# A change to a kernel

A Trainium2 kernel in Tile. Each change is traced through the code before it is run; then its result is given, and at the end why.

## The inputs

From the reference program:

~~~python
D_MODEL = 1024
BATCH = 1
SEQ = 1024
DEPTH = 1
CHUNK = 64
D_MIX = D_MODEL
LRU_WIDTH = D_MIX // 4
LRU_HEADS = 4
LRU_HEAD_DIM = LRU_WIDTH // LRU_HEADS
CONV_WIDTH = 4
LRU_C = 8.0
FOX_WIDTH = D_MIX // 2
FOX_HEAD_DIM = 64
FOX_HEADS = FOX_WIDTH // FOX_HEAD_DIM
Q_BLOCK = 128
RWKV_WIDTH = D_MIX - LRU_WIDTH - FOX_WIDTH
RWKV_HEAD_DIM = 64
RWKV_HEADS = RWKV_WIDTH // RWKV_HEAD_DIM
DECAY_RANK = 32
AAA_RANK = 32
GATE_RANK = 64
N_GROUPS = 4
EXPERTS_PER_GROUP = 4
N_EXPERTS = N_GROUPS * EXPERTS_PER_GROUP
TOP_K = 2
D_EXPERT = 256
NORM_EPS = 1e-6
GN_EPS = 64e-5
LRU_COLS = 2 * LRU_WIDTH
FOX_COLS = 3 * FOX_WIDTH + FOX_HEADS
RWKV_COLS = 3 * RWKV_WIDTH + DECAY_RANK + AAA_RANK + GATE_RANK
D_IN = LRU_COLS + FOX_COLS + RWKV_COLS
kernel_name = 'hybrid_rglru_fox_rwkv7_hiermoe'
~~~

## The kernel

This version passes the check below. Parts that the changes do not touch are left out, as marked.

~~~python
import math
from contextlib import ExitStack
import numpy as np
import concourse.bass as bass
import concourse.tile as tile
from concourse import mybir
from concourse._compat import with_exitstack
F32 = mybir.dt.float32
F16 = mybir.dt.float16
BF16 = mybir.dt.bfloat16
I32 = mybir.dt.int32
AF = mybir.ActivationFunctionType
ALU = mybir.AluOpType
AX = mybir.AxisListType
PSUM = bass.MemoryType.PSUM
DRAM = bass.MemoryType.DRAM
IOA = bass.IndirectOffsetOnAxis
P = 128
S = 1024
D = 1024
NT = S // P
NK = D // P
CH = 64
NCH = S // CH
NE = 16
CAP = 192
EPS = 1e-6
GN_EPS = 64e-5
EXPW = math.exp(-0.5)
WS = 256.0
LS = 64.0
NQ = 7
W3 = 1.6
W2 = 1.0
FMC = (((7, 0),), ((7, 1),), ((6, 0),), ((6, 1), (0, 0)), ((5, 0),), ((5, 1), (1, 0)), ((4, 0),), ((4, 1), (2, 0)), ((3, 0),))
FMT = ((2,), (5,), (2, 5), (1, 4, 6), (1, 3, 5, 7), (0, 1, 3, 5, 6))
NPS = ((0, 0, 0),)
PBO = 2
FSM = False
WC = 0.75
WT = (31.0, 28.0)
FX = (11.0, 0.5, 1e9)
W0 = 2.0
W1 = 3.0
PSPL = True
PLO = True
HPO = 3000
NEW = 6
MTI = 2
SQV = (1, 3, 5, 7)
HFO = (0,)
MK = (4, 7)
WEX = {0: 0}
LOP = 0
NEST = 5
GOE = 2
PF = 3
GB = 2
OB = 2
TSC = {0: (4, 5), 1: (6, 7), 3: (8,), 4: (9, 10), 5: (11,), 7: (12,), 8: (13, 14), 9: (15,)}
OSC = 4.0
PSH = 12.0 * math.log(2.0)
PV = {}
_c = 0
for _n, _w in (("mu", 7), ("w0", 2), ("a0", 2), ("kk", 2), ("ka", 2), ("rk", 2), ("lng", 2), ("lnb", 2),
               ("cw", 8), ("cb", 2), ("ba", 2), ("bx", 2), ("lam", 2), ("lg", 2), ("fg", 4), ("g1", 8)):
    PV[_n] = _c
    _c += _w
NPV = _c
BR = {}
# ... lines 71 to 74 left out
NBR = _c
CF = {}
# ... lines 77 to 82 left out
NCF = _c
NC0 = CF["mq"][0]
@with_exitstack
def hybrid_layer(ctx: ExitStack, tc: tile.TileContext, d, out, dbg=None, stop=99):
    nc = tc.nc
    V, A, G, PE = nc.vector, nc.scalar, nc.gpsimd, nc.tensor
    cnt = [0]
    def T(pool, shape, dt, tag, bufs=None):
        cnt[0] += 1
        kw = {} if bufs is None else {"bufs": bufs}
        return pool.tile(shape, dt, tag=tag, name=f"{tag}_{cnt[0]}", **kw)
    def pool(name, side=None, bufs=1, **kw):
        return tc.tile_pool(name=name, bufs=bufs, side=side, reuse_waits="tile", **kw)
    def dump(name, ap):
        if dbg is not None and name in dbg:
            nc.sync.dma_start(dbg[name], ap)
    cms = {}
    def opn(name, side=None):
        cms[name] = pool(name, side)
        return cms[name].__enter__()
    def cls(*names):
        for n in names:
            cms.pop(n).__exit__(None, None, None)
    def opnp(name, side=None):
        cms[name] = tc.tile_pool(name=name, bufs=1, space=PSUM, reuse_waits="tile", side=side)
        return cms[name].__enter__()
    pc = ctx.enter_context(pool("pc"))
    py = opn("py")
    psA = opnp("psA", "right")
    psH = opnp("psH")
    pd = ctx.enter_context(tc.tile_pool(name="pd", bufs=1, space=DRAM))
    def PA():
        return T(psA, [P, 1024], F32, "pa", bufs=2)
    def PB():
        return T(fst["psB"], [P, 512], F32, "pb", bufs=4)
    cf = T(pc, [P, NC0], F32, "cf")
    nc.sync.dma_start(cf[:, 0:P], d["cf"][:, 0:P])
    xts = [None] * NT
    wsts = {}
    pw = opn("pw")
    ph = opn("ph")
    pa4 = opn("pa4")
    hT = [T(ph, [P, 2, NK, 512], F16, f"h{k}") for k in range(2)]
    px = opn("px", "right")
    def wload(src):
        st = T(pw, [P, NK, P], F32, "wst", bufs=3)
        nc.sync.dma_start(st, src)
        return st
    pv = T(pc, [P, NPV], F32, "pv")
    for t in range(NT):
        xts[t] = T(px, [P, D], F32, f"xt{t}")
        nc.sync.dma_start(xts[t], d["x"][t * P:(t + 1) * P, :])
        if t == 1:
            nc.sync.dma_start(pv, d["pv"])
        if t == 5:
            wsts[0] = wload(d["wt"][0])
    wsts[1] = wload(d["wt"][1])
    nc.sync.dma_start(cf[:, P:NC0], d["cf"][:, P:NC0])
    mqk = T(px, [P, 2 * P], F32, "mqk")
    nc.sync.dma_start(mqk, d["cf"][:, NC0:NC0 + 2 * P])
    def C(n):
        return cf[:, CF[n][0]:CF[n][1]]
    def vec(n, i=0):
        return pv[:, PV[n] + i:PV[n] + i + 1]
    ident = C("id")
    brow = T(pc, [P, NBR - 1024], F32, "brow")
    nc.sync.dma_start(brow, d["br"][:, 1024:NBR].partition_broadcast(P))
    def B(n):
        return brow[:, BR[n][0] - 1024:BR[n][1] - 1024]
    lrf = T(px, [P, 3, 256], F32, "lrf")
    nc.sync.dma_start(lrf, d["lrw"])
    lrw = T(pc, [P, 4, 256], F16, "lrw")
    A.activation(lrw[:, 0:3], lrf, AF.Copy, scale=WS)
    V.scalar_tensor_tensor(lrw[32:64, 0:2], lrf[32:64, 0:2], WS, lrw[32:64, 0:2], op0=ALU.mult, op1=ALU.subtract)
    V.scalar_tensor_tensor(lrw[64:128, 3], lrf[64:128, 2], WS, lrw[64:128, 2], op0=ALU.mult, op1=ALU.subtract)
    wab = T(pc, [P, 2, 128], F32, "wab")
    nc.sync.dma_start(wab, d["wab"])
# ... lines 160 to 173 left out
    G.memset(epsb[:, 0:1], EPS)
    G.memset(epsb[:, 1:2], EPS * WS * WS)
    G.memset(epsb[:, 2:3], GN_EPS)
    G.memset(epsb[:, 3:4], 0.0)
    A.activation(epsb[:, 3:4], epsb[:, 3:4], AF.Sqrt)
    omu = T(pc, [P, 7], F32, "omu")
    mu2 = T(pc, [P, 7], F32, "mu2")
    muv = pv[:, PV["mu"]:PV["mu"] + 7]
    V.tensor_scalar(omu, muv, -1.0 / WS, 1.0 / WS, op0=ALU.mult, op1=ALU.add)
    V.tensor_scalar(mu2, muv, 1.0 / WS, None, op0=ALU.mult)
    oka = T(pc, [P, 2], F32, "oka")
    V.tensor_scalar(oka, pv[:, PV["ka"]:PV["ka"] + 2], -1.0, 1.0, op0=ALU.mult, op1=ALU.add)
    yT = [None] * NK
    def split(src, hi, lo, scale=1.0, pool=False):
        if pool:
            G.tensor_scalar(src, src, scale, None, op0=ALU.mult)
            A.copy(hi, src)
            G.tensor_tensor(lo, src, hi, op=ALU.subtract)
        else:
            A.activation(hi, src, AF.Copy, scale=scale)
            V.scalar_tensor_tensor(lo, src, scale, hi, op0=ALU.mult, op1=ALU.subtract)
    def inv_sqrt(dst, src, scale, bias, tmp):
        A.activation(tmp, src, AF.Sqrt, scale=scale, bias=bias)
        V.reciprocal(dst, tmp)
    def softplus(dst, u, n, pl, pin=False):
        au = T(pl, [P, n], F32, "sp_a")
        V.tensor_scalar(au, u, -1.0, None, op0=ALU.mult)
        V.tensor_tensor(au, au, u, op=ALU.max)
        e = T(pl, [P, n], F32, "sp_e")
        ex_ = A.activation(e, au, AF.Exp, scale=-1.0)
        if pin:
            tc.keep_in_program_order(ex_)
        den = T(pl, [P, n], F32, "sp_d")
        V.tensor_scalar(den, e, 2.0, None, op0=ALU.add)
        V.reciprocal(den, den)
        z = T(pl, [P, n], F32, "sp_z")
        V.tensor_tensor(z, e, den, op=ALU.mult)
        z2 = T(pl, [P, n], F32, "sp_z2")
        V.tensor_tensor(z2, z, z, op=ALU.mult)
# ... lines 213 to 217 left out
        V.tensor_tensor(acc, acc, z, op=ALU.mult)
        V.tensor_scalar(den, u, 0.0, None, op0=ALU.max)
        V.tensor_tensor(dst, den, acc, op=ALU.add)
    ss = T(px, [P, NT], F32, "ss1")
    rs = T(px, [P, NT], F32, "rs1")
    for q in range(4):
        dgs = []
        for t in (2 * q, 2 * q + 1):
            xn = T(px, [P, D], F32, "xn", bufs=2)
            if t in SQV:
                V.scalar_tensor_tensor(xn, xts[t], 1.0, xts[t], op0=ALU.mult, op1=ALU.mult, accum_out=ss[:, t:t + 1])
            else:
                A.activation(xn, xts[t], AF.Square, accum_out=ss[:, t:t + 1])
            tm = T(px, [P, 1], F32, "rt", bufs=2)
# ... lines 232 to 235 left out
        for k2 in range(4):
# ... lines 237 to 240 left out
                    PE.matmul(ps[:, j * 256 + i * P:j * 256 + (i + 1) * P], xts[2 * q + i][:, k * P:(k + 1) * P], dgs[i],
                              start=True, stop=True)
            for j in range(2):
                k = 2 * k2 + j
                tl = slice((q % 2) * 256, (q % 2) * 256 + 256)
                A.activation(hT[q // 2][:, 0, k, tl], ps[:, j * 256:(j + 1) * 256], AF.Copy, scale=vec("g1", k))
                V.scalar_tensor_tensor(hT[q // 2][:, 1, k, tl], ps[:, j * 256:(j + 1) * 256], vec("g1", k),
                                       hT[q // 2][:, 0, k, tl], op0=ALU.mult, op1=ALU.subtract)
    cls("px", "psH")
    psR = opnp("psR")
    cws = T(pa4, [P, 8], F32, "cws")
    V.tensor_scalar(cws, pv[:, PV["cw"]:PV["cw"] + 8], 1.0 / WS, None, op0=ALU.mult)
    lu = T(pa4, [P, 2], F32, "lu")
    V.tensor_scalar(lu, pv[:, PV["lam"]:PV["lam"] + 2], -1.0, None, op0=ALU.mult)
    spl = T(pa4, [P, 2], F32, "spl")
    softplus(spl, lu, 2, pa4, True)
    p8 = T(pa4, [P, 2], F32, "p8")
    V.tensor_scalar(p8, spl, 8.0, None, op0=ALU.mult)
    m8 = T(pa4, [P, 2], F32, "m8")
    V.tensor_scalar(m8, spl, -8.0, None, op0=ALU.mult)
    def inproj_T(i, mids={}):
        st = wsts.pop(i) if i in wsts else wload(d["wt"][i])
        w = T(pw, [P, 2, NK, P], F16, "w16", bufs=2)
        split(st, w[:, 0], w[:, 1], WS)
        ps = PA()
        for hfs in ((0,), (1,)) if i in HFO else ((0, 1),):
            for k in range(NK):
                if k in mids:
                    yield from mids[k]()
                for wi, hi in ((0, 0), (0, 1), (1, 0)):
                    for hf in hfs:
                        PE.matmul(ps[:, hf * 512:(hf + 1) * 512], w[:, wi, k, :], hT[hf][:, hi, k, :],
                                  start=(k == 0 and wi == 0 and hi == 0), stop=(k == NK - 1 and wi == 1))
                        yield 0.213
        return ps
    def shifted(ps, i, dst):
        A.activation(dst, ps, AF.Copy, scale=omu[:, i:i + 1])
        V.scalar_tensor_tensor(dst[:, 1:], ps[:, 0:S - 1], mu2[:, i:i + 1], dst[:, 1:], op0=ALU.mult, op1=ALU.add)
    pr = opn("pr", "right")
    def RA():
        return T(psR, [P, 1024], F32, "ra", bufs=1)
    def RB():
        return T(psR, [P, 512], F32, "rb", bufs=2)
    def Q(shape=None, dt=F32, bufs=NQ):
        return T(pr, shape or [P, S], dt, "q4", bufs=bufs)
    kri = T(pr, [P, NCH, 3, CH], F32, "kri")
    G.tensor_copy(kri[0:64, :, 1, :], ident[0:64, 0:64].unsqueeze(1).to_broadcast([64, NCH, CH]))
    G.tensor_copy(kri[64:128, :, 2, :], ident[64:128, 64:128].unsqueeze(1).to_broadcast([64, NCH, CH]))
    zbd = [T(pr, [P, 2, CH], F32, f"zbd{i}") for i in range(2)]
    ls = T(pr, [P, 3, S], F16, "ls")
    def mm2(ps, lhsT, rhs_t, lo, hi):
        for hf in range(2):
            PE.matmul(ps[:, hf * 512:(hf + 1) * 512], lhsT, rhs_t[lo:hi, hf * 512:(hf + 1) * 512], start=True, stop=True)
    def c3(ap):
        return ap.rearrange("p (c t) -> p c t", c=NCH)
    def low_rank():
        ps = yield from inproj_T(0)
        lr = Q()
        shifted(ps, 0, lr)
        A.activation(lr[0:32], lr[0:32], AF.Tanh)
        A.activation(lr[64:128], lr[64:128], AF.Sigmoid)
        for j, (a, b, c) in enumerate(((0, 32, 64), (32, 64, 64), (64, 128, 0))):
            A.activation(ls[a:b, j], lr[a:b], AF.Copy, scale=LS)
            V.scalar_tensor_tensor(ls[c:c + b - a, j], lr[a:b], LS, ls[a:b, j], op0=ALU.mult, op1=ALU.subtract)
        V.tensor_copy(ls[32:64, 0], ls[0:32, 0])
        V.tensor_copy(ls[0:32, 1], ls[32:64, 1])
    def in_k(ct, res, mids={}):
        kt_ = T(pr, [P, S], F32, "kraw")
        ps = yield from inproj_T(1 + 3 * ct, mids)
        shifted(ps, 1 + 3 * ct, kt_)
        res[ct] = [kt_, None, None]
    def in_r(ct, res, mids={}):
        rt_ = T(pr, [P, S], F32, "rraw")
        ps = yield from inproj_T(2 + 3 * ct, mids)
        shifted(ps, 2 + 3 * ct, rt_)
        res[ct][1] = rt_
    def in_v(ct, res, mids={}):
        vt_ = T(pr, [P, CH + S], F32, "vt")
        G.memset(vt_[:, 0:CH], 0.0)
        ps = yield from inproj_T(3 + 3 * ct, mids)
        shifted(ps, 3 + 3 * ct, vt_[:, CH:])
        res[ct][2] = vt_
    def rwkv(ct, res):
        cs = slice(ct * P, (ct + 1) * P)
        kt_ = res[0]
        kk = Q()
        A.activation(kk, kt_, AF.Copy, scale=vec("kk", ct))
        sq = Q()
        A.activation(sq, kk, AF.Square)
# ... lines 330 to 336 left out
        rnb = sq
        A.copy(rnb.rearrange("p (a b) -> p a b", b=64), rn.unsqueeze(2).to_broadcast([P, 16, 64]))
        yield W0
        ps = RA()
        mm2(ps, lrw[0:96, 0, cs], ls[:, 0], 0, 96)
        sg = Q()
        A.activation(sg, ps, AF.Sigmoid, bias=vec("w0", ct), scale=1.0 / (LS * WS))
        cum = Q()
        V.tensor_tensor_scan(cum, smask.rearrange("p c t -> p (c t)"), sg, 0.0, op0=ALU.mult, op1=ALU.add)
        yield W2
        ps = RA()
        mm2(ps, lrw[0:96, 1, cs], ls[:, 1], 0, 96)
        at = Q()
        A.activation(at, ps, AF.Sigmoid, bias=vec("a0", ct), scale=1.0 / (LS * WS))
        gin = sg
        A.activation(gin, cum, AF.Exp, scale=-EXPW)
        gl = T(pr, [P, NCH], F32, "gl")
        G.tensor_copy(gl, c3(gin)[:, :, CH - 1])
        ginv = cum
        A.activation(ginv, cum, AF.Exp, scale=EXPW)
        yield 1.6
        ps = RA()
        for t in range(NT):
            PE.transpose(ps[:, t * P:(t + 1) * P], rnb[:, t * P:(t + 1) * P], ident)
        V.tensor_tensor(kk, kk, ps, op=ALU.mult)
# ... lines 362 to 365 left out
        V.tensor_tensor(kk, kk, at, op=ALU.mult)
        for i in range(2):
            V.tensor_tensor(bk[i][:, :, 0, :], c3(kk)[:, 8 * i:8 * i + 8], c3(ginv)[:, 8 * i:8 * i + 8], op=ALU.mult)
        A.activation(at, at, AF.Identity, scale=vec("ka", ct), bias=oka[:, ct:ct + 1])
        V.tensor_tensor(kt_, kt_, at, op=ALU.mult)
        for i in range(2):
# ... lines 372 to 412 left out
        ps = RA()
# ... lines 414 to 438 left out
        ps = RA()
# ... lines 440 to 443 left out
        ps = RA()
# ... lines 445 to 449 left out
        on = uv
# ... lines 451 to 455 left out
        def norm4(g):
            g4 = slice(4 * g, 4 * g + 4)
            V.tensor_reduce(st[:, 0, g4], og[:, g4], axis=AX.X, op=ALU.add)
            A.activation(st[:, 1, g4], st[:, 0, g4], AF.Copy, scale=-1.0 / CH)
            V.tensor_tensor(og[:, g4], og[:, g4], st[:, 1, g4].unsqueeze(2).to_broadcast([P, 4, CH]), op=ALU.add)
            A.activation(osq, og[:, g4], AF.Square)
            V.tensor_reduce(st[:, 0, g4], osq, axis=AX.X, op=ALU.add)
            inv_sqrt(st[:, 2, g4], st[:, 0, g4], 1.0 / CH, epsb[:, 2:3], st[:, 1, g4])
            o8 = slice(4 * (g % 2), 4 * (g % 2) + 4)
            G.memset(on[g // 2][0:64, o8, 0], 0.0)
            G.memset(on[g // 2][64:128, o8, 1], 0.0)
            for h in range(2):
                os_ = slice(64 - 64 * h, 128 - 64 * h)
                V.tensor_tensor(on[g // 2][os_, o8, h, :], og[os_, g4], st[os_, 2, g4].unsqueeze(2).to_broadcast([64, 4, CH]),
                                op=ALU.mult)
        def out4(g):
            for c in range(4 * g, 4 * g + 4):
                PE.matmul(yps[:, c * CH:(c + 1) * CH], on[c // 8][:, c % 8].rearrange("p h v -> p (h v)"), C("si"),
                          start=True, stop=True)
        yield 1.5
        for c in range(NCH):
# ... lines 477 to 501 left out
            for h in range(2):
                os_ = slice(64 - 64 * h, 128 - 64 * h)
                A.copy(og[os_, c, :], p3[os_, h * CH:(h + 1) * CH])
            if c % 4 == 3:
                norm4(c // 4)
            if c % 4 == 2 and c > 4:
                out4(c // 4 - 1)
        gps = [RB(), RB()]
        yield 6.0
        out4(3)
        yr = Q()
        for i in range(2):
            hs_ = slice(512 * i, 512 * i + 512)
            A.activation(yr[:, hs_], yps[:, hs_], AF.Identity, scale=vec("lng", ct), bias=vec("lnb", ct))
        V.tensor_tensor(yr, yr, bv, op=ALU.add)
        y = T(py, [P, 2, S], F16, f"y{6 + ct}")
        for i in range(2):
            hs_ = slice(512 * i, 512 * i + 512)
            PE.matmul(gps[i], lrw[:, 2, cs], ls[:, 2, hs_], start=True, stop=False)
            PE.matmul(gps[i], lrw[64:128, 3, cs], ls[64:128, 2, hs_], start=False, stop=True)
            V.scalar_tensor_tensor(yr[:, hs_], gps[i], 1.0 / (LS * WS), yr[:, hs_], op0=ALU.mult, op1=ALU.mult)
        yT[6 + ct] = y
        split(yr, y[:, 0], y[:, 1])
    NL = 6
    def L():
        return T(pa4, [P, S], F32, "a4", bufs=NL)
    xcs, gis, rs_, ges, hss = {}, {}, {}, {}, {}
    def lru_x(ct):
        ps = yield from inproj_T(7 + ct)
        raw = rs_[ct] = L()
        A.copy(raw, ps)
        xc = xcs[ct] = L()
        A.activation(xc, raw, AF.Identity, scale=cws[:, 6 + ct:7 + ct], bias=vec("cb", ct))
        for j in range(3):
            sh = 3 - j
            V.scalar_tensor_tensor(xc[:, sh:], raw[:, 0:S - sh], cws[:, 2 * j + ct:2 * j + ct + 1], xc[:, sh:],
                                   op0=ALU.mult, op1=ALU.add)
    def gate_a(ct):
        ps = PA()
        mm2(ps, wab[:, ct], xcs[ct], 0, P)
        A.activation(rs_[ct], ps, AF.Sigmoid, bias=vec("ba", ct))
        yield 1.7
    def gate_b(ct):
        ps = PA()
        mm2(ps, wxb[:, ct], xcs[ct], 0, P)
        gi = gis[ct] = L()
        A.activation(gi, ps, AF.Sigmoid, bias=vec("bx", ct))
        lru_scan(ct)
        yield 1.7
    def lru_scan(ct):
        xc, r, gi = xcs[ct], rs_[ct], gis[ct]
        V.tensor_tensor(gi, gi, xc, op=ALU.mult)
        tau = xc
        A.activation(tau, r, AF.Tanh, scale=p8[:, ct:ct + 1])
        A.activation(r, r, AF.Exp, scale=m8[:, ct:ct + 1])
        a2 = L()
        A.activation(a2, r, AF.Square)
        V.scalar_tensor_tensor(tau, a2, 1.0, tau, op0=ALU.add, op1=ALU.mult)
        A.activation(tau, tau, AF.Sqrt)
        V.tensor_tensor(gi, gi, tau, op=ALU.mult)
        hss[ct] = a2
        V.tensor_tensor_scan(a2, r, gi, 0.0, op0=ALU.mult, op1=ALU.add)
    def lru_out(ct):
        ps = yield from inproj_T(9 + ct)
        r = rs_[ct]
        A.activation(r, ps, AF.Gelu_apprx_tanh, scale=1.0 / WS)
        V.tensor_tensor(hss[ct], hss[ct], r, op=ALU.mult)
    lrs = T(pa4, [P, NT], F32, "lrs")
    ltm = T(pa4, [P, NT], F32, "ltm")
    lst = {}
    def lru_norm():
        sqs = []
        for ct in range(2):
            sq = L()
            A.activation(sq, hss[ct], AF.Square)
            sqs.append(sq)
        G.tensor_tensor(sqs[0], sqs[0], sqs[1], op=ALU.add)
        yield 0.01
        lst["sqs"] = sqs
    def lru_norm1():
        sqs = lst["sqs"]
        pn = PB()
        for t in range(NT):
            PE.matmul(pn[:, t:t + 1], sqs[0][:, t * P:(t + 1) * P], C("ones")[:, 0:1], start=True, stop=True)
        inv_sqrt(lrs, pn[:, 0:NT], 1.0 / 256, epsb[:, 0:1], ltm)
        rb = sqs[0]
        A.copy(rb.rearrange("p (t c) -> p t c", t=NT), lrs.unsqueeze(2).to_broadcast([P, NT, P]))
        yield 2.0
    def lru_norm2():
        rb = lst["sqs"][0]
        for hf in range(2):
            ps = PB()
            for t in range(4):
                PE.transpose(ps[:, t * P:(t + 1) * P], rb[:, (4 * hf + t) * P:(4 * hf + t + 1) * P], ident)
            for ct in range(2):
                V.tensor_tensor(hss[ct][:, hf * 512:(hf + 1) * 512], hss[ct][:, hf * 512:(hf + 1) * 512], ps, op=ALU.mult)
        for ct in range(2):
            y = T(py, [P, 2, S], F16, f"y{ct}")
            yT[ct] = y
            A.activation(y[:, 0], hss[ct], AF.Copy, scale=vec("lg", ct))
            V.scalar_tensor_tensor(y[:, 1], hss[ct], vec("lg", ct), y[:, 0], op0=ALU.mult, op1=ALU.subtract)
        yield 0.9
    qd = T(pd, [S, 8, P], F16, "qd")
# ... lines 605 to 609 left out
    V.tensor_scalar(gqk, gqk, 0.125, None, op0=ALU.mult)
    bia = T(pc, [P, NT, 8], F32, "bia")
    def attn_proj(which, hh, mids={}):
        w = T(pw, [P, 2, NK, 256], F16, "w16", bufs=2)
        for i in range(2):
            st = wload(d["wq"][3 * hh + which][:, :, i * P:(i + 1) * P])
            split(st, w[:, 0, :, i * P:(i + 1) * P], w[:, 1, :, i * P:(i + 1) * P], WS, PSPL and (which, hh, i) not in NPS)
        for tq in range(4):
            ps = PB()
            for ti in range(2):
                t = 2 * tq + ti
                if t in mids:
                    yield from mids[t]()
                for k in range(NK):
                    for hi, wi in ((0, 0), (0, 1), (1, 0)):
                        PE.matmul(ps[:, ti * 256:(ti + 1) * 256], hT[t // 4][:, hi, k, (t % 4) * P:(t % 4) * P + P],
                                  w[:, wi, k], start=(k == 0 and hi == 0 and wi == 0), stop=(k == NK - 1 and hi == 1))
                        yield 0.107
            p3 = ps.rearrange("p (n v) -> p n v", v=64)
            ns = slice(8 * (tq % 2), 8 * (tq % 2) + 8)
            rows = slice(512 * (tq // 2), 512 * (tq // 2) + 512)
            if which == 2:
                if tq % 2 == 0:
                    v1 = T(pa4, [P, 16, 129], F16, "a4", bufs=NL)
                    G.memset(v1[:, :, 64:65], 1.0)
                A.activation(v1[:, ns, 0:64], p3, AF.Copy, scale=1.0 / WS)
                V.scalar_tensor_tensor(v1[:, ns, 65:129], p3, 1.0 / WS, v1[:, ns, 0:64], op0=ALU.mult, op1=ALU.subtract)
                if tq % 2:
                    nc.sync.dma_start(vd[rows, 4 * hh:4 * hh + 4].rearrange("(t p) h c -> p t (h c)", p=P),
                                      v1.rearrange("p (t h) c -> p t (h c)", t=4))
                continue
            if tq % 2 == 0:
                sq = L()
                s3 = sq.rearrange("p (n v) -> p n v", v=64)
                dst = T(pa4, [P, 16, 2, 64], F16, "a4", bufs=NL)
            A.activation(s3[:, ns].rearrange("p n v -> p (n v)"), ps, AF.Square)
            qss = T(pa4, [P, 3, 8], F32, "qss", bufs=2)
            V.tensor_reduce(qss[:, 0], s3[:, ns], axis=AX.X, op=ALU.add)
            inv_sqrt(qss[:, 2], qss[:, 0], 1.0 / 64, epsb[:, 1:2], qss[:, 1])
# ... lines 649 to 661 left out
    fst = {}
    def forget1():
# ... lines 664 to 668 left out
        for t in range(NT):
            for k in range(NK):
                for hi, wi in ((0, 0), (0, 1), (1, 0)):
                    PE.matmul(pf_[:, t * 8:t * 8 + 8], hT[t // 4][:, hi, k, (t % 4) * P:(t % 4) * P + P], wf16[:, wi, k],
                              start=(k == 0 and hi == 0 and wi == 0), stop=(k == NK - 1 and hi == 1))
        u = T(pa4, [P, 64], F32, "fu")
        V.scalar_tensor_tensor(u.rearrange("p (t h) -> p t h", h=8), pf_[:, 0:64].rearrange("p (t h) -> p t h", h=8),
                               -1.0 / WS, B("fb").unsqueeze(1).to_broadcast([P, NT, 8]), op0=ALU.mult, op1=ALU.subtract)
        spf = T(pa4, [P, 64], F32, "spf")
        softplus(spf, u, 64, pa4)
        fst["spf"] = spf
        yield 4.0
    def forget2():
        spf = fst["spf"]
        ps = PB()
        PE.matmul(ps[:, 0:64], C("ones"), spf, start=True, stop=True)
        PE.matmul(ps[:, 64:128], C("tri"), spf, start=True, stop=True)
        ex = T(pa4, [P, 64], F32, "ex")
        G.memset(ex[:, 0:8], 0.0)
        for t in range(1, NT):
            V.tensor_tensor(ex[:, 8 * t:8 * t + 8], ex[:, 8 * t - 8:8 * t], ps[:, 8 * t - 8:8 * t], op=ALU.add)
        ncq = T(pa4, [P, NT, 8], F32, "ncq")
        V.tensor_tensor(ncq.rearrange("p t h -> p (t h)"), ps[:, 64:128], ex, op=ALU.add)
        V.tensor_scalar(bia, ncq, PSH, None, op0=ALU.add)
        cst = T(pa4, [P, NT, 8, 2], F16, "cst")
        V.tensor_scalar(cst[:, :, :, 0], ncq, 1.0 / 64, None, op0=ALU.mult)
        V.scalar_tensor_tensor(cst[:, :, :, 1], ncq, 1.0 / 64, cst[:, :, :, 0], op0=ALU.mult, op1=ALU.subtract)
        fst["cst"] = cst
        yield 0.2
    def forget3():
        cst = fst["cst"]
        pst = PB().bitcast(F16)[:, 0:S]
        for t in range(NT):
            PE.transpose(pst[0:16, t * P:(t + 1) * P], cst[:, t].rearrange("p h r -> p (h r)"), id16)
        crow = T(pa4, [16, S], F16, "crow")
        V.tensor_copy(crow, pst[0:16, :])
        nc.sync.dma_start(crd, crow)
        yield 0.5
    ins, nxt = {}, {}
    wo = [None] * 4
    def wload_o(i):
        w = wo[i] = T(pw, [P, 2, 2, D], F16, "w16", bufs=2)
        for j in range(2):
            st = T(pw, [P, D], F32, "wst", bufs=3)
            nc.sync.dma_start(st, d["wo"][i][:, j])
            split(st, w[:, 0, j], w[:, 1, j], WS)
    mxs = {}
    def fload0():
        qk = fst["qk"] = T(pa4, [P, 2, S], F16, "a4", bufs=NL)
        mxs[0] = T(pa4, [P, 2, NT], F32, "mx0")
        nc.sync.dma_start(qk[:, 0], qd[:, 0, :], transpose=True)
        nc.sync.dma_start(qk[:, 1], kd.rearrange("s h c -> s (h c)")[:, 64:192], transpose=True)
        nc.sync.dma_start(qk[64:68, 0], d["qr"][0])
        nc.sync.dma_start(qk[64:66, 1], crd[0:2, :])
        nc.sync.dma_start(qk[66:68, 1], d["qr"][1, 2:4])
        yield 0.01
    def fmax0(*cs):
        q0, k0 = fst["qk"][:, 0], fst["qk"][:, 1]
        ps, o = PB(), 0
        for qt, i in cs:
            s0, s1 = 512 * i, min((qt + 1) * P, 512 * i + 512)
            n = s1 - s0
            dg = s1 == (qt + 1) * P
            PE.matmul(ps[:, o:o + n], q0[0:68, qt * P:(qt + 1) * P], k0[0:68, s0:s1], start=True, stop=not dg)
            if dg:
                PE.matmul(ps[:, o + n - P:o + n], idb, mqb, start=False, stop=True)
            V.tensor_reduce(mxs[0][:, i, qt:qt + 1], ps[:, o:o + n], axis=AX.X, op=ALU.max)
            o += n
        yield 0.213 * o / 512
    def wo_first():
        wload_o(0)
        yield 0.01
    def dense():
        yield from low_rank()
        yield from in_k(0, ins)
        yield from in_r(0, ins)
        yield from in_v(0, ins)
        yield from lru_x(0)
        yield from lru_x(1)
        ga = [{MK[0]: lambda c=c: gate_a(c), MK[1]: lambda c=c: gate_b(c)} for c in range(2)]
        yield from in_k(1, nxt, ga[0])
        yield from in_r(1, nxt, ga[1])
        yield from lru_out(0)
        yield from lru_out(1)
        yield from in_v(1, nxt)
        ins[1] = nxt[1]
        yield from lru_norm()
        cls("psA")
        fst["psB"] = opnp("psB", "right")
        for _ in range(PBO):
            PB()
        fm = [lambda c=c: fmax0(*c) for c in FMC]
        seq = [lru_norm1, lru_norm2, forget1, forget2, forget3, fload0] + fm + [wo_first]
        i = 0
        for j, (a, b) in enumerate(((0, 0), (1, 0), (2, 0), (0, 1), (1, 1), (2, 1))):
            m = {}
            for t in FMT[j]:
                m[t] = seq[i]
                i += 1
            yield from attn_proj(a, b, m)
        fst["post"] = seq[i:]
        wload_o(3)
    with tc.manual_schedule(engines={mybir.EngineType.PE}):
        dn = dense()
        def dfill(t):
            while t > 0:
                c = next(dn, None)
                if c is None:
                    return
                t -= c
        for ct in range(2):
            while ct not in ins:
                dfill(0.1)
            rw = rwkv(ct, ins[ct])
            dfill(W1)
            while True:
# ... lines 785 to 788 left out
                dfill(w)
    cls("psR", "pr")
    pf = opn("pf", "right")
    psF = opnp("psF")
    def FB(tag, dt=F32, bufs=1):
        t = T(psF if tag in ("s", "ob") else psM, [P, 512], F32, tag, bufs=bufs)
        return t if dt == F32 else t.bitcast(dt)
    KPL = (0, 2, 4, 6, 8, 10)
    KHV = (3, 7)
    KHP = ()
    MAXO = (0, 1, 2, 3, 4, 5, 6, 7)
    MXO, SHA, SHB, PRI = -2, 7, 9, 2
    LAG, FST = 3, 1
    FIL = (2, 2, 2, 2, 2, 2, 2, 2, 2, 2, 2, 2)
    NSB, NM, NO, NOP = 2, 2, 2, 2
    ops_, obs, pvs = {}, {}, {}
    def vload(i, j):
        nc.sync.dma_start(vst[i][j].rearrange("p t h c -> p t (h c)"),
                            vd[512 * i:512 * i + 512, 4 * j:4 * j + 4].rearrange("(t p) h c -> p t (h c)", p=P))
    def fox_pre(h, first=False):
        q3, k1, k2, ql, kh = (T(pf, [P, S], F16, n, bufs=b) for n, b in (("q3", 3), ("k1", 3), ("k2", 2), ("ql", 2), ("kh", 3)))
        sm = nc.scalar if first and FSM else nc.sync
        nc.sync.dma_start(q3, qd[:, h, :], transpose=True)
        nc.sync.dma_start(kh, kd[:, h, :], transpose=True)
# ... lines 813 to 824 left out
    def fox_max(h, qt, tag="m", nb=NM):
        q3, k1 = ops_[h][0:2]
        n = (qt + 1) * P
        for i, s0 in enumerate(range(0, n, 512)):
            s1 = min(n, s0 + 512)
            sp = FB(tag, bufs=nb)[:, 0:s1 - s0]
            PE.matmul(sp, q3[0:68, qt * P:(qt + 1) * P], k1[0:68, s0:s1], start=True, stop=(s1 < n))
            if s1 == n:
                PE.matmul(sp[:, s1 - s0 - P:s1 - s0], idb, mqb, start=False, stop=True)
            V.tensor_reduce(mxs[h][:, i, qt:qt + 1], sp, axis=AX.X, op=ALU.max)
    def fox_shift(h, tag="m", nb=NM):
        mx = mxs[h][:, 0]
        V.tensor_tensor(mx[:, 4:8], mx[:, 4:8], mxs[h][:, 1, 4:8], op=ALU.max)
        mst = T(pf, [P, NT, 4], F16, "mst", bufs=2)
        G.memset(mst[:, :, 0:2], 64.0)
        V.tensor_scalar(mst[:, :, 2], mx, -1.0 / 64, None, op0=ALU.mult)
        V.scalar_tensor_tensor(mst[:, :, 3], mx, -1.0 / 64, mst[:, :, 2], op0=ALU.mult, op1=ALU.subtract)
        yield
        ps = FB(tag, F16, bufs=nb)
        for t in range(NT):
            PE.transpose(ps[64:68, t * P:(t + 1) * P], mst[:, t], id16)
        A.copy(ops_[h][0][64:68, :], ps[64:68, :])
    SEGS = [(0, kt) for kt in range(4)] + [(1, kt) for kt in range(NT)]
    def fox_av(h, seg):
        i, kt = SEGS[seg]
        q3, _, k2, ql, kh = ops_[h]
# ... lines 851 to 859 left out
        pfx = T(pf, [P, 512], F32, "pfx", bufs=5)[:, 0:n]
        A.activation(pfx, sp, AF.Exp, bias=bia[:, kt, h:h + 1])
        pth = T(pf, [P, 512], F16, "pth", bufs=6)[:, 0:n]
        ptl = T(pf, [P, 512], F16, "ptl", bufs=6)[:, 0:n]
# ... lines 864 to 866 left out
        elif seg in KHP:
            G.tensor_scalar(pth, pfx, 1.0, 1.0, op0=ALU.mult, op1=ALU.mult)
        else:
            A.activation(pth, sp, AF.Exp, bias=bia[:, kt, h:h + 1])
        (G if seg in KPL else V).tensor_tensor(ptl, pfx, pth, op=ALU.subtract)
    def fox_pv(h, seg):
        i, kt = SEGS[seg]
# ... lines 874 to 880 left out
        for qt in range(s0 // P, s1 // P):
            j = qt % 4
            qs = slice(qt * P - s0, (qt + 1) * P - s0)
            PE.matmul(ob[:, j * 65:j * 65 + 65], pth[:, qs], vv, start=(kt == 0 and j == 0), stop=False,
                      skip_group_check=True)
# ... lines 886 to 906 left out
    def partial():
        for t in range(NT):
            qs = slice(t * P, (t + 1) * P)
            if t >= 4:
                i, j = 1 + (t - 4) // 2, t % 2
                st = T(po, [P, D], F32, "xp", bufs=2)
                nc.sync.dma_start(st, d["wo"][i][:, j])
                split(st, wo[i][:, 0, j], wo[i][:, 1, j], WS)
            xp = T(po, [P, D], F32, "xp", bufs=2)
            nc.sync.dma_start(xp, d["x"][qs, :])
            for hf in range(2):
                ps = FB("op", bufs=NOP)
                cs = slice(hf * 512, hf * 512 + 512)
                for k in (0, 1, 6, 7):
                    for yi, wi in ((0, 0), (0, 1), (1, 0)):
                        PE.matmul(ps, yT[k][:, yi, qs], wo[k // 2][:, wi, k % 2, cs],
                                  start=(k == 0 and yi == 0 and wi == 0), stop=(k == 7 and yi == 1))
                        yield
                V.scalar_tensor_tensor(xp[:, cs], ps, 1.0 / WS, xp[:, cs], op0=ALU.mult, op1=ALU.add)
            nc.sync.dma_start(xpd[qs, :], xp)
    with tc.manual_schedule(engines={mybir.EngineType.PE}):
        fox_pre(1)
        vload(0, 0)
        vload(1, 0)
        dfill(FX[0])
        for _ in fox_shift(0, "s", NSB):
            dfill(FX[1])
        dfill(FX[2])
    cls("psB", "pa4", "ph")
    po = opn("po")
    for i in (1, 2):
        wo[i] = T(po, [P, 2, 2, D], F16, f"wo{i}")
    for c in range(4):
        yT[2 + c] = T(po, [P, 2, S], F16, f"yf{c}")
    psM = opnp("psM", "right")
    def rnorm(tq, h):
        if h < 7:
            return
        ts = slice(4 * tq, 4 * tq + 4)
        V.tensor_reduce(orr[:, 0, ts], oss[:, ts], axis=AX.X, op=ALU.add)
        inv_sqrt(orr[:, 2, ts], orr[:, 0, ts], 1.0 / 512, epsb[:, 0:1], orr[:, 1, ts])
        V.tensor_scalar(orr[:, 2, ts], orr[:, 2, ts], 1.0 / (WS * OSC), None, op0=ALU.mult)
    def otrans(c, tq):
        ps = FB("op", bufs=NOP)
        for ti in range(4):
            PE.transpose(ps[:, ti * P:(ti + 1) * P], oal[tq][:, ti, c * P:(c + 1) * P], ident)
        qs = slice(tq * 512, (tq + 1) * 512)
        A.activation(yT[2 + c][:, 0, qs], ps, AF.Copy, scale=fg4[:, c:c + 1])
        V.scalar_tensor_tensor(yT[2 + c][:, 1, qs], ps, fg4[:, c:c + 1], yT[2 + c][:, 0, qs], op0=ALU.mult, op1=ALU.subtract)
    TRS = {}
    for c in range(4):
        TRS[2 * c + 1, 7] = (c, 0)
        if c < 3:
            TRS[2 * c + 2, 4] = (c, 1)
    with tc.manual_schedule(engines={mybir.EngineType.PE}):
# ... lines 962 to 964 left out
        def at(u, f):
            sched.setdefault(max(u, 0), []).append(f)
        for h in range(1, 8):
            b = 12 * (h - 1)
            for qt in range(NT):
                at(b + MXO + qt + (0 if h > 1 else -MXO), lambda h=h, qt=qt: fox_max(h, qt))
            at(b + SHA, lambda h=h: sh.update({h: fox_shift(h)}) or next(sh[h], None))
            at(b + SHB, lambda h=h: next(sh[h], None))
# ... lines 973 to 993 left out
        for _ in fill:
            pass
        rnorm(1, 7)
        otrans(3, 1)
    cls("psM", "psF", "pf")
    psA = opnp("psA")
    psO = opnp("psO")
    def PO(tag, dt=F32, bufs=2):
        t = T(psO, [P, 512], F32, tag, bufs=bufs)
        return t if dt == F32 else t.bitcast(dt)
    pk = opn("pk", "right")
    pe = opn("pe", "right")
    pt = opn("pt")
    wx = {}
    def wexp(e, pool_=False):
        r = wx.setdefault(e, [])
        for i in range(len(r), 3):
            st = T(pe, [P, 2048], F32, "est", bufs=NEST)
            src = d["wgu"][e, i].rearrange("p k c -> p (k c)") if i < 2 else d["wdn"][e].rearrange("p k c -> p (k c)")
            nc.sync.dma_start(st, src)
            w = T(pe, [P, 2, 2048], F16, "e16", bufs=NEW)
            sc = WS if e < GOE else go
            A.activation(w[:, 0], st, AF.Copy, scale=sc)
            V.scalar_tensor_tensor(w[:, 1], st, sc, w[:, 0], op0=ALU.mult, op1=ALU.subtract)
            r.append(w)
# ... lines 1019 to 1022 left out
    wr16 = T(pt, [P, 2, NK, 20], F16, "wr16")
    split(wrs, wr16[:, 0], wr16[:, 1], WS)
    sio = T(pt, [P, 384], F32, "sio")
    nc.scalar.dma_start(sio, d["cf"][:, CF["stri"][0]:CF["iota"][1]])
    stri16 = T(pt, [P, P], F16, "stri16")
    V.tensor_copy(stri16, sio[:, 0:P])
    one16 = T(pt, [P, P], F16, "one16")
    V.tensor_copy(one16, C("ones"))
    zt = T(po, [P, D], F32, "xp", bufs=2)
    G.memset(zt, 0.0)
    nc.sync.dma_start(out[S:S + P, :], zt)
    nc.sync.dma_start(out[S + P:S + CAP, :], zt[0:CAP - P])
    td = T(pd, [S, 2 * D], F16, "td")
    lg = T(pt, [P, NT, 20], F32, "lg")
    tmask = T(pt, [P, NE, NT], F32, "tmask")
    G.memset(tmask, 1.0)
    G.memset(tmask[:, :, 0:1], 0.0)
    iota16 = T(pk, [P, 256], F16, "iota16")
    G.tensor_copy(iota16, sio[:, P:384])
    go = T(pk, [P, 1], F32, "go")
    info = T(pk, [P, NE, NT, 5], F16, "info")
    G.tensor_copy(info[:, :, :, 0], C("tokid").unsqueeze(1).to_broadcast([P, NE, NT]))
    G.memset(info[:, :, :, 4], 1.0)
    s2 = T(pt, [P, 4, NT], F32, "s2")
    for t in range(NT):
        qs = slice(t * P, (t + 1) * P)
        if t in WEX:
            wexp(WEX[t])
        ps = PA()
        order = (2, 3, 4, 5)
        HF = [slice(0, 512), slice(512, 1024)]
        for hf in range(2):
            for k in order:
                for yi, wi in ((0, 0), (0, 1), (1, 0)):
                    PE.matmul(ps[:, HF[hf]], yT[k][:, yi, qs], wo[k // 2][:, wi, k % 2, HF[hf]],
                              start=(k == order[0] and yi == 0 and wi == 0), stop=(k == order[-1] and yi == 1))
        xr = T(py, [P, D], F32, f"y{(0, 1, 6, 7)[t % 4]}")
        nc.sync.dma_start(xr, xpd[qs, :])
        x1 = xr
        tf = T(pw, [P, D], F32, "wst", bufs=3)
        for hf in range(2):
            V.scalar_tensor_tensor(x1[:, HF[hf]], ps[:, HF[hf]], orr[:, 2, t:t + 1], xr[:, HF[hf]], op0=ALU.mult,
                                   op1=ALU.add)
            A.activation(tf[:, HF[hf]], x1[:, HF[hf]], AF.Square, accum_out=s2[:, hf, t:t + 1])
            if hf == 0:
                V.tensor_scalar(s2[:, 2, t:t + 1], s2[:, 0, t:t + 1], 1.0 / D, EPS, op0=ALU.mult, op1=ALU.add)
        nc.sync.dma_start(out[qs, :], x1)
        inv_sqrt(s2[:, 3, t:t + 1], s2[:, 1, t:t + 1], 1.0 / D, s2[:, 2, t:t + 1], s2[:, 0, t:t + 1])
        tw = T(pw, [P, 2, 2, D], F16, "w16", bufs=2)
        t16 = tw[:, 0]
        tT = tw[:, 1].rearrange("p a (k c) -> p a k c", k=NK)
        for hf in range(2):
            V.scalar_tensor_tensor(tf[:, HF[hf]], x1[:, HF[hf]], s2[:, 3, t:t + 1], g2b[:, HF[hf]], op0=ALU.mult, op1=ALU.mult)
            A.copy(t16[:, 0, HF[hf]], tf[:, HF[hf]])
            (G if t < LOP else V).tensor_tensor(t16[:, 1, HF[hf]], tf[:, HF[hf]], t16[:, 0, HF[hf]], op=ALU.subtract)
            for i in range(2):
                pq = PO("tr", F16)
                for k in range(4 * hf, 4 * hf + 4):
                    PE.transpose(pq[:, (k % 4) * P:(k % 4 + 1) * P], t16[:, i, k * P:(k + 1) * P], id16)
                dst = tT[:, i, 4 * hf:4 * hf + 4].rearrange("p k c -> p (k c)")
                if i == 0:
                    A.copy(dst, pq[:, 0:512])
                else:
                    V.tensor_copy(dst, pq[:, 0:512])
        nc.sync.dma_start(td[qs, :], t16.rearrange("p a b -> p (a b)"))
        ps = PO("lg")
        for k in range(NK):
            for hi, wi in ((0, 0), (0, 1), (1, 0)):
                PE.matmul(ps[:, 0:20], tT[:, hi, k], wr16[:, wi, k], start=(k == 0 and hi == 0 and wi == 0),
                          stop=(k == NK - 1 and hi == 1))
        V.scalar_tensor_tensor(lg[:, t], ps[:, 0:20], 1.0 / WS, brow[:, BR["gb"][0] - 1024:BR["eb"][1] - 1024],
                               op0=ALU.mult, op1=ALU.add)
    dump("lg", lg)
    def R(*shape):
        cnt[0] += 1
        return pt.tile([P] + list(shape), F32, tag=f"r{cnt[0]}", name=f"r{cnt[0]}")
    def bc(ap, *sh):
        return ap.unsqueeze(len(sh)).to_broadcast([P] + list(sh))
    def first_max(vals, *sh):
        d4 = C("d4").unsqueeze(1)
# ... lines 1103 to 1105 left out
        V.tensor_reduce(m, vals, axis=AX.X, op=ALU.max)
# ... lines 1107 to 1110 left out
        V.tensor_reduce(em, eq, axis=AX.X, op=ALU.max)
# ... lines 1112 to 1121 left out
    def tge(ap):
        return ap.rearrange("p (g e) t -> p t g e", e=4)
    oe = R(NT, 4, 4)
    V.tensor_tensor(oe, o1, o2, op=ALU.add)
    sel4 = bc(sel, NT, 4, 4)
    V.tensor_tensor(tge(M16), oe, sel4, op=ALU.mult)
    Mf = M16.rearrange("p e t -> p (e t)")
    ps = PO("lg")
# ... lines 1130 to 1133 left out
    ps = PO("lg")
# ... lines 1135 to 1137 left out
    V.tensor_tensor(posm, posm, M16, op=ALU.mult)
    V.tensor_scalar(go, posm[:, 0, 0:1], 0.0, WS, op0=ALU.mult, op1=ALU.add)
    gx = R(NT, 4)
    V.tensor_tensor(gx, gl_, bc(gm, NT, 4), op=ALU.subtract)
    A.activation(gx, gx, AF.Exp)
    gp = R(NT)
    V.tensor_reduce(gp, gx, axis=AX.X, op=ALU.add)
    V.tensor_scalar(gp, gp, 1.0 / 4096.0, None, op0=ALU.mult)
    dd = R(NT, 4)
    V.tensor_tensor(dd, m2, m1, op=ALU.subtract)
    A.activation(dd, dd, AF.Exp)
    w1 = R(NT, 4)
    V.scalar_tensor_tensor(w1, dd, 1.0, bc(gp, NT, 4), op0=ALU.add, op1=ALU.mult)
    V.reciprocal(w1, w1)
    V.tensor_tensor(w1, w1, sel, op=ALU.mult)
    w2 = R(NT, 4)
    V.tensor_tensor(w2, w1, dd, op=ALU.mult)
    V.tensor_tensor(o1, o1, bc(w1, NT, 4, 4), op=ALU.mult)
    V.tensor_tensor(o2, o2, bc(w2, NT, 4, 4), op=ALU.mult)
    W = R(NE, NT)
    V.tensor_tensor(tge(W), o1, o2, op=ALU.add)
# ... lines 1159 to 1167 left out
    V.tensor_reduce(nr, rds, axis=AX.X, op=ALU.add)
# ... lines 1169 to 1173 left out
    def PM(tag, n=512, dt=F32, bufs=1):
        t = T(psM, [P, n], F32, tag, bufs=bufs)
        return t if dt == F32 else t.bitcast(dt)
    pm = opn("pm")
    out2 = out.rearrange("r (h c) -> (r h) c", h=2)
    def onehot(e):
        oh = T(pm, [P, NT, 256], F16, "oh", bufs=OB)
        for t in range(NT):
            V.tensor_scalar(oh[:, t], iota16, posm[:, e, t:t + 1], None, op0=ALU.is_equal)
        return oh
    def table_mm(e, j, oh, ps):
        for b in range(2):
            for t in range(NT):
                PE.matmul(ps[:, (2 * j + b) * 5:(2 * j + b) * 5 + 5], oh[:, t, b * P:(b + 1) * P], info[:, e, t],
                          start=(t == 0), stop=(t == NT - 1))
# ... lines 1189 to 1197 left out
        gi = T(pm, [P, 8], I32, "gi", bufs=3)
# ... lines 1199 to 1209 left out
    def gather(e, j, tab):
        gi = tab[1]
        g1 = T(pm, [P, 2 * D], F16, "g1", bufs=GB)
        G.indirect_dma_start(g1, None, td, IOA(ap=gi[:, 2 * j:2 * j + 1], axis=0), bounds_check=S - 1)
        g2 = T(pm, [64, 2 * D], F16, "g2", bufs=GB)
        G.indirect_dma_start(g2, None, td, IOA(ap=gi[0:64, 2 * j + 1:2 * j + 2], axis=0), bounds_check=S - 1)
        return g1, g2
# ... lines 1217 to 1236 left out
        def hidden(c):
            A.activation(sg[:, c], pg[0][:, c], AF.Silu, scale=1.0 / WS)
            V.scalar_tensor_tensor(sg[:, c], pg[1][:, c], 1.0 / WS, sg[:, c], op0=ALU.mult, op1=ALU.mult)
            A.copy(hdf[:, 0, c], sg[:, c])
            V.tensor_tensor(hdf[:, 1, c], sg[:, c], hdf[:, 0, c], op=ALU.subtract)
# ... lines 1242 to 1256 left out
        ww, gi, si = tab
# ... lines 1258 to 1273 left out
        A.activation(ya, pa_, AF.Copy, scale=ww[:, 2 * j:2 * j + 1])
# ... lines 1275 to 1280 left out
    TABS = ((0, 1), (1, 3), (4, 4), (8, 4), (12, 4))
# ... lines 1282 to 1285 left out
            def oh_(x):
                if x < NE and x not in ohs:
                    ohs[x] = onehot(x)
            def tm_(x):
                if x >= NE:
                    return
                e0, j, n = grp[x]
                if j == 0:
                    pss[e0] = PM("tb")
                table_mm(x, j, ohs[x], pss[e0])
                if j == n - 1:
                    tb = table(pss[e0], n)
                    for i in range(n):
                        tabs[e0 + i] = (i, tb)
            def gath(e):
                if e < NE:
                    gs[e] = gather(e, *tabs[e])
            def newtg():
                return T(pm, [P, 2, NK, CAP], F16, "tg", bufs=2)
# ... lines 1305 to 1342 left out
    def put(n, a):
        c[:, CF[n][0]:CF[n][1]] = a
# ... lines 1345 to 1371 left out
def _pack(inp):
# ... lines 1373 to 1377 left out
    for ct in range(2):
# ... lines 1379 to 1382 left out
    def kp(m):
        return m.reshape(NK, P, -1).transpose(1, 0, 2)
# ... lines 1385 to 1394 left out
    def put(n, v):
        v = v.reshape(-1, P).T
        pv[:, PV[n]:PV[n] + v.shape[1]] = v
# ... lines 1398 to 1408 left out
    for j, (k, n) in enumerate((("rwkv_w2", 3), ("rwkv_a2", 3), ("rwkv_g2", 2))):
        lrw[0:n * a[k][0].shape[0], j] = np.tile(a[k][0], (n, 1))
    o["lrw"] = lrw
    def bd(m):
        r = np.zeros((P, 2, P), np.float32)
        for h in range(4):
            q = 64 * (h % 2)
            r[q:q + 64, h // 2, q:q + 64] = m[h]
        return r
# ... lines 1418 to 1426 left out
_OUT = ((S + CAP, D), "float32")
def kernel(**inputs):
# ... lines 1429 to 1432 left out
    for name, a in _pack(inputs).items():
        arrays[f"in_{name}_dram"] = a
        d[name] = nc.dram_tensor(f"in_{name}_dram", a.shape, mybir.dt.from_np(a.dtype), kind="ExternalInput").ap()
    out = nc.dram_tensor("out_0_dram", _OUT[0], mybir.dt.from_np(np.dtype(_OUT[1])), kind="ExternalOutput").ap()
# ... lines 1437 to 1441 left out
~~~

## The check

Each version is built for the chip and then run in the instruction-level simulator with its race detector on. The run must end, and the outputs must be finite and agree with the reference within bounds. A version can fail by a data race, a semaphore race, a deadlock, NaN or inf, wrong values, a read of memory that it has not written, or a refusal by the build. The simulator fills memory that was never written with NaN and refuses most reads of bytes that still belong to an earlier tile. Tile gives a tile its slot at its first write; tiles of one tag take their slots in the order in which the code first writes them, while other ready work may be reordered; a deadlock over slots is found when the kernel is built. The race detector takes semaphore waits and drains, with what follows from them, as order. Queue order serves between TensorE's matmuls and transposes, except in the row-tile case below; on another engine it does not order a compute instruction's write after an earlier compute instruction's read, whatever the distance. It also counts as data races, when nothing orders them, two engines on one PSUM bank and 32-partition quadrant, reads included; two matmuls from different row tiles of one tiling mode into one bank and quadrant; and two Pool instructions in which different Q7 cores both read or both write the same 16 partitions, the cores being counted from each operand's start partition. A wait on an engine's compute instruction covers its earlier compute instructions. Most reads of SBUF or PSUM bytes last written under another tensor's name are refused, padding included.

## Change 1, to the kernel above

~~~diff
--- before.py
+++ after.py
@@ -33,9 +33,8 @@
 W3 = 1.6
 W2 = 1.0
 FMC = (((7, 0),), ((7, 1),), ((6, 0),), ((6, 1), (0, 0)), ((5, 0),), ((5, 1), (1, 0)), ((4, 0),), ((4, 1), (2, 0)), ((3, 0),))
-FMT = ((2,), (5,), (2, 5), (1, 4, 6), (1, 3, 5, 7), (0, 1, 3, 5, 6))
-NPS = ((0, 0, 0),)
-PBO = 2
+FMT = ((2,), (5,), (0, 5), (0, 2, 7), (1, 3, 5, 7), (0, 1, 3, 5, 6))
+NPS = ()
 FSM = False
 WC = 0.75
 WT = (31.0, 28.0)
@@ -111,10 +110,12 @@
     psA = opnp("psA", "right")
     psH = opnp("psH")
     pd = ctx.enter_context(tc.tile_pool(name="pd", bufs=1, space=DRAM))
-    def PA():
-        return T(psA, [P, 1024], F32, "pa", bufs=2)
+    pbn = [0]
     def PB():
-        return T(fst["psB"], [P, 512], F32, "pb", bufs=4)
+        return T(psA, [P, 512], F32, "pb", bufs=4)
+    def PB2():
+        return [PB(), PB()]
+    HS = (slice(0, 512), slice(512, 1024))
     cf = T(pc, [P, NC0], F32, "cf")
     nc.sync.dma_start(cf[:, 0:P], d["cf"][:, 0:P])
     xts = [None] * NT
@@ -262,20 +263,22 @@
         st = wsts.pop(i) if i in wsts else wload(d["wt"][i])
         w = T(pw, [P, 2, NK, P], F16, "w16", bufs=2)
         split(st, w[:, 0], w[:, 1], WS)
-        ps = PA()
+        ps = PB2()
         for hfs in ((0,), (1,)) if i in HFO else ((0, 1),):
             for k in range(NK):
                 if k in mids:
                     yield from mids[k]()
                 for wi, hi in ((0, 0), (0, 1), (1, 0)):
                     for hf in hfs:
-                        PE.matmul(ps[:, hf * 512:(hf + 1) * 512], w[:, wi, k, :], hT[hf][:, hi, k, :],
+                        PE.matmul(ps[hf], w[:, wi, k, :], hT[hf][:, hi, k, :],
                                   start=(k == 0 and wi == 0 and hi == 0), stop=(k == NK - 1 and wi == 1))
                         yield 0.213
         return ps
     def shifted(ps, i, dst):
-        A.activation(dst, ps, AF.Copy, scale=omu[:, i:i + 1])
-        V.scalar_tensor_tensor(dst[:, 1:], ps[:, 0:S - 1], mu2[:, i:i + 1], dst[:, 1:], op0=ALU.mult, op1=ALU.add)
+        for hf in range(2):
+            A.activation(dst[:, HS[hf]], ps[hf], AF.Copy, scale=omu[:, i:i + 1])
+        for lo, hi, src in ((1, 512, ps[0][:, 0:511]), (512, 513, ps[0][:, 511:512]), (513, S, ps[1][:, 0:511])):
+            V.scalar_tensor_tensor(dst[:, lo:hi], src, mu2[:, i:i + 1], dst[:, lo:hi], op0=ALU.mult, op1=ALU.add)
     pr = opn("pr", "right")
     def RA():
         return T(psR, [P, 1024], F32, "ra", bufs=1)
@@ -290,7 +293,7 @@
     ls = T(pr, [P, 3, S], F16, "ls")
     def mm2(ps, lhsT, rhs_t, lo, hi):
         for hf in range(2):
-            PE.matmul(ps[:, hf * 512:(hf + 1) * 512], lhsT, rhs_t[lo:hi, hf * 512:(hf + 1) * 512], start=True, stop=True)
+            PE.matmul(ps[hf] if isinstance(ps, list) else ps[:, HS[hf]], lhsT, rhs_t[lo:hi, HS[hf]], start=True, stop=True)
     def c3(ap):
         return ap.rearrange("p (c t) -> p c t", c=NCH)
     def low_rank():
@@ -529,7 +532,8 @@
     def lru_x(ct):
         ps = yield from inproj_T(7 + ct)
         raw = rs_[ct] = L()
-        A.copy(raw, ps)
+        for hf in range(2):
+            A.copy(raw[:, HS[hf]], ps[hf])
         xc = xcs[ct] = L()
         A.activation(xc, raw, AF.Identity, scale=cws[:, 6 + ct:7 + ct], bias=vec("cb", ct))
         for j in range(3):
@@ -537,15 +541,17 @@
             V.scalar_tensor_tensor(xc[:, sh:], raw[:, 0:S - sh], cws[:, 2 * j + ct:2 * j + ct + 1], xc[:, sh:],
                                    op0=ALU.mult, op1=ALU.add)
     def gate_a(ct):
-        ps = PA()
+        ps = PB2()
         mm2(ps, wab[:, ct], xcs[ct], 0, P)
-        A.activation(rs_[ct], ps, AF.Sigmoid, bias=vec("ba", ct))
+        for hf in range(2):
+            A.activation(rs_[ct][:, HS[hf]], ps[hf], AF.Sigmoid, bias=vec("ba", ct))
         yield 1.7
     def gate_b(ct):
-        ps = PA()
+        ps = PB2()
         mm2(ps, wxb[:, ct], xcs[ct], 0, P)
         gi = gis[ct] = L()
-        A.activation(gi, ps, AF.Sigmoid, bias=vec("bx", ct))
+        for hf in range(2):
+            A.activation(gi[:, HS[hf]], ps[hf], AF.Sigmoid, bias=vec("bx", ct))
         lru_scan(ct)
         yield 1.7
     def lru_scan(ct):
@@ -564,7 +570,8 @@
     def lru_out(ct):
         ps = yield from inproj_T(9 + ct)
         r = rs_[ct]
-        A.activation(r, ps, AF.Gelu_apprx_tanh, scale=1.0 / WS)
+        for hf in range(2):
+            A.activation(r[:, HS[hf]], ps[hf], AF.Gelu_apprx_tanh, scale=1.0 / WS)
         V.tensor_tensor(hss[ct], hss[ct], r, op=ALU.mult)
     lrs = T(pa4, [P, NT], F32, "lrs")
     ltm = T(pa4, [P, NT], F32, "ltm")
@@ -753,10 +760,6 @@
         yield from in_v(1, nxt)
         ins[1] = nxt[1]
         yield from lru_norm()
-        cls("psA")
-        fst["psB"] = opnp("psB", "right")
-        for _ in range(PBO):
-            PB()
         fm = [lambda c=c: fmax0(*c) for c in FMC]
         seq = [lru_norm1, lru_norm2, forget1, forget2, forget3, fload0] + fm + [wo_first]
         i = 0
@@ -932,7 +935,7 @@
         for _ in fox_shift(0, "s", NSB):
             dfill(FX[1])
         dfill(FX[2])
-    cls("psB", "pa4", "ph")
+    cls("psA", "pa4", "ph")
     po = opn("po")
     for i in (1, 2):
         wo[i] = T(po, [P, 2, 2, D], F16, f"wo{i}")
@@ -1048,7 +1051,7 @@
         qs = slice(t * P, (t + 1) * P)
         if t in WEX:
             wexp(WEX[t])
-        ps = PA()
+        ps = T(psA, [P, 1024], F32, "pa", bufs=2)
         order = (2, 3, 4, 5)
         HF = [slice(0, 512), slice(512, 1024)]
         for hf in range(2):
~~~

### Trace

1. Hunks in order.
 - Constants: `FMT[2]` becomes (0, 5), `FMT[3]` becomes (0, 2, 7), `NPS` becomes empty, `PBO` goes.
 - `PA` goes. `PB` now draws tag `pb` (4 × [P, 512] F32) from `psA`. `PB2` and `HS` are added, and `pbn` is added unused.
 - `inproj_T` takes two one-bank tiles. `shifted` reads them in halves.
 - `mm2` takes a list or a tile.
 - `lru_x` uses two half copies, and `gate_a`, `gate_b` and `lru_out` each use two half activations.
 - `dense` no longer closes `psA` and opens `psB`. The later `cls` names `psA` instead of `psB`.
 - The out-projection loop creates tag `pa` directly.

2. PSUM space. A [P, 512] F32 tile is 2048 bytes per partition, one bank. `psA` held 2 × 2 banks and now holds 4 × 1. `psR` prints `ra` 1 × 2 and `rb` 2 × 1, so 4 + 4 = 8 banks, as before. After `psR` closes, `psF` opens beside `psA`. Then `cls("psA", "pa4", "ph")` precedes `psM = opnp("psM", "right")`, so the right side is empty when `psM` opens. The later `psA = opnp("psA")` has `pa` at 4 banks and `psO` has `tr` 2 and `lg` 2, which makes 8. Space is unchanged.

3. Names. Does `PB` see the wrong pool after `psA` is rebound? All printed `PB` calls lie in `dense`. `seq` has 6 + 9 + 1 = 16 entries and `FMT` has 1+1+2+3+4+5 = 16, so `fst["post"]` is empty. The fill `dfill(FX[2])`, with 1e9, exhausts `dn` before `cls("psA", ...)`. In the out-projection loop `T(psA, [P, 1024], F32, "pa", bufs=2)` runs after the rebinding. `cms` has the key `psA` when it is popped. Printed text keeps no use of `PA`, `PBO` or `fst["psB"]`. The source of `pf_` in `forget1` is left out, so nothing is assumed about it.

4. `shifted` by hand; the old form is dst[t] += mu2 · ps[t-1] for t = 1 to 1023.
 - New (1, 512, `ps[0][:, 0:511]`): 511 outputs, 511 inputs, t = 1 reads column 0 and t = 511 reads column 510.
 - (512, 513, `ps[0][:, 511:512]`): one element, token 511.
 - (513, S, `ps[1][:, 0:511]`): 511 elements, t = 513 reads token 512 and t = 1023 reads token 1022.
 
 The union covers 1..1023 exactly once. The base is written by two activations over 0:512 and 512:1024. For `vt_[:, CH:]` the view is S wide, so `HS` fits. Each VectorE instruction has one PSUM input plus an SBUF input and an SBUF output, which is legal; the Trainium skill (PSUM page) limits only two tensor inputs from PSUM. Values are the same.

5. Could ScalarE and VectorE collide on one bank here? The first `scalar_tensor_tensor` reads bank `ps[0]` and needs `dst[:, 1:512]`, written by the activation that reads `ps[0]`, so that pair is ordered by data. The one-column instruction also reads `ps[0]`, but its `dst[:, 512:513]` comes from the second activation, which reads `ps[1]`. In the queue, that second activation follows the first on ScalarE if kept in order; if it were reordered first, the reads of `ps[0]` would still be one tensor and one bank, which Tile serializes between two engines. The accesses therefore stay ordered by semaphore. Both halves of the dependence sit inside single tiles, so nothing spans two tensor names.

6. `inproj_T` accumulation. For i = 0, `HFO` gives hfs (0,) then (1,): 24 matmuls go to `ps[0]`, then 24 to `ps[1]`, each with `start` at its own first matmul and `stop` at k = 7, wi = 1. For i = 1, (0, 1) alternates the two banks: k = 0, wi = 0, hi = 0 starts both. The Trainium skill (PSUM page) says `first_mm` clears the whole bank over the quadrants written. Each group now has a bank of its own, so neither start clears the other. The operands and row span (128 partitions) are unchanged.

7. Slots with mids: does `in_k(1)` run out of `pb`? `MK` = (4, 7). At k = 0, `ps[0]` and `ps[1]` are first written: two slots held. At k = 4, `gate_a` writes two more: four held. At k = 7, `gate_b` needs two slots. The two `gate_a` tiles are released by their Sigmoids, whose inputs are the `gate_a` matmuls already issued and the `rs_` tile already owned. The held `ps` pair is not needed. Earlier the same point had one of two 2-bank slots held and the other reused, so each old slot maps to one new pair.

8. Could a wait on `kraw`, `rraw` or `vt` block TensorE? Those tags have one buffer, so `shifted` for ct = 1 waits for readers in `rwkv(0)`, and its pair remains held meanwhile. The PE order depends on the yields. `inproj_T` still yields 0.213 per matmul and the gates 1.7, so the interleave up to `lru_norm` is unchanged, and the pair occupancy with it. After it, if the `in_v(1)` pair is still held, two `pb` slots circulate. An `attn_proj` output plus one mid's tile needs two. For `lru_norm2`, each half's tile is released by the two multiplies into `hss`, which need no later matmul. The old version put `psB` over the same four banks and had to await those readers as well, so no new cycle appears.

9. Moved mids. In trip j = 2, `forget1` runs at t = 0 and `forget2` at t = 5. In j = 3: `forget3` at 0, `fload0` at 2, first `fmax0` at 7. Then four and four more, then `wo_first` at j = 5, t = 6.
 - At t = 0, `ps = PB()` is called before the mid but first written after it. The slot is given at first write, so `pf_` comes ahead and `ps` follows; no partial group is open.
 - `fst["spf"]`, `fst["cst"]` and `crd` are each produced earlier in sequence.
 - `fload0` reads `qd` and `kd` columns of heads 0 to 2, from j = 0 and j = 1, both traced before j = 3.

10. Does `qk` take its `a4` slot at a worse place? Trip (0, 1) first writes `sq` after t = 1 and again after t = 5, and `dst` after t = 3 and again after t = 7. With `fload0` at t = 4 the order was sq, dst, qk, sq, dst. At t = 2 it falls between the first `sq` and the first `dst`. The order becomes sq, qk, dst, sq, dst, likely no worse, and the `qk` DMAs await earlier DRAM writes and a free `a4` slot.

11. `NPS = ()`. The test `(which, hh, i) not in NPS` is now true for (0, 0, 0), so `split` takes the pool branch: GpSimd scales `st` in place, ScalarE copies it to fp16, GpSimd subtracts. All are SBUF operands starting at partition 0 over 128 partitions, so each core keeps its own 16. The branch already serves the other `attn_proj` loads. The scale 256 is a power of two, so hi and lo keep the same values. The reader of `st` before its slot returns is the final subtraction, tracked on the tile.

12. `mm2` and the LRU parts. `isinstance(ps, list)` is true for `PB2()` and selects `ps[hf]`; `RA()` is a tile and gets `ps[:, HS[hf]]`, the old slice. `raw`, `gi` and `rs_` are written in both halves before full-width reads, so no column stays unwritten. The biases and scales are the same [P, 1] views. `gate_a` overwrites `raw`, whose earlier VectorE reads for `xc` are traced before it and are write-after-read dependencies on the same tile.

13. Weighing. No fault follows from the printed lines. The riskiest new access is the one-column read `ps[0][:, 511:512]` beside ScalarE's half reads, closed by single-tile bank tracking; next is pressure on the four `pb` slots, closed by `gate_a`'s Sigmoids needing nothing later. What remains is slot timing in the build and the left-out parts. The forecast is that the version passes.

Verdict before the run: it passes the check (chance of passing: 87 in 100).

### Result

The version passed the check.

## Why change 1 passed

A near version deadlocked:

~~~text
DeadlockException: Deadlock detected!
Tile w16_203_1293 (needed by I-1294, InstActivation from kernel.py::195) is waiting for a slot of tag 'w16' of pool 'pw' (bufs=2); all of that tag's slots are held by w16_171_1033, w16_182_1116.
Tile wst_266_1720 (needed by I-1721, InstDMACopy from kernel.py::131) is waiting for a slot of tag 'wst' of pool 'pw' (bufs=3); all of that tag's slots are held by wst_202_1291, wst_222_1428, wst_243_1571.
Tile pb1_176_1086 (needed by I-1088, InstMatmult from kernel.py::297) is waiting for a slot of tag 'pb1' of pool 'psA' (bufs=1); all of that tag's slots are held by pb1_172_1036.
[cut]
~~~

From that version to this one:

~~~diff
--- before.py
+++ after.py
@@ -113,6 +113,5 @@
     pbn = [0]
     def PB():
-        pbn[0] += 1
-        return T(psA, [P, 512], F32, f"pb{pbn[0] % 4}")
+        return T(psA, [P, 512], F32, "pb", bufs=4)
     def PB2():
         return [PB(), PB()]
~~~

The tightest place is `in_k(1, nxt, ga[0])`. `inproj_T` keeps its pair `ps = PB2()` open across the mids: `gate_a` runs at k = 4 and `gate_b` at k = 7, and the last accumulating matmuls come after both in the hand-ordered TensorE stream. Three pairs are drawn while `psA` holds only four banks.

`return T(psA, [P, 512], F32, "pb", bufs=4)` lets any free slot serve. `gate_b` takes the two that `gate_a`'s Sigmoids release, and the open pair is not needed.

The near version chose a tag by counting calls, `f"pb{pbn[0] % 4}"`, with one buffer each. The message shows `pb1_172_1036` holding the slot that `pb1_176_1086` wants for a matmul at the `mm2` line. Counting `T` calls from `w16_171` gives the open pair 172 and 173, `gate_a` 174 and 175, and `gate_b` 176 and 177. After `gi`, `a2`, `rraw` and `wst`, the next `w16` is 182, which the message also prints. So the fifth draw came back to `pb1`, still held by the open projection. Its remaining matmuls stand behind `gate_b`'s matmul, so neither can go.

The rule comes from the message (a tile waits for a slot of its own tag) and from the code's order.

On a chip. No chip run of this version is shown, and a pass in the simulator leaves that open.

The trace in hindsight. The forecast was right. Step 7 decided it: four banks held at k = 4, and `gate_b` served by `gate_a`'s release. It did not say that the single tag of four is what makes this possible.

Two false steps. Step 3, "All printed `PB` calls lie in `dense`": they lie in helpers such as `PB2`, `lru_norm1`, `attn_proj`, `forget2` and `fmax0`, which `dense` drives. Step 9, "heads 0 to 2": `kd[:, h, :]` is transposed into a 128-partition tile, so a head has 128 columns and 64:192 touches heads 0 and 1.

Steps 3, 8, 9 and 10 leaned on partly left-out `forget1`, `attn_proj` and `rwkv`. The pass settles their doubts about slots and the earlier mids for this check.

To carry over. When a change splits a PSUM tile into several drawn from a small set, list the tiles held open across interleaved work in the hand-ordered TensorE stream, and check whether a new tile may take any free slot or is tied by its tag to one that is still held.
